# A change to a kernel

A Trainium2 kernel in raw Bass. Each change is traced through the code before it is run; then its result is given, and at the end why.

## The inputs

From the reference program:

~~~python
D_MODEL = 1024
BATCH = 1
SEQ = 256
DEPTH = 2
HEAD_DIM = 64
MIX_WIDTH = D_MODEL
N_HEADS_A = (MIX_WIDTH // 2) // (2 * HEAD_DIM)
DV_A = 2 * HEAD_DIM
N_HEADS_B = (MIX_WIDTH // 2) // HEAD_DIM
DILATED_PATTERNS = ((128, 1), (512, 4), (2048, 16))
N_HEADS_C = (MIX_WIDTH // 2) // HEAD_DIM
MOBA_BLOCK = 256
MOBA_TOPK = 3
MOBA_Q_CHUNK = 16
N_HEADS_D = (MIX_WIDTH // 2) // HEAD_DIM
FORGET_BIAS_INIT = 4.0
Q_BLOCK = 128
NUM_BUCKETS = 32
MAX_DISTANCE = 128
N_BIAS_HEADS = max(N_HEADS_A + N_HEADS_B, N_HEADS_C)
D_FF = -(-8 * D_MODEL // (3 * 256)) * 256
LN_EPS = 1e-5
DEEPNORM_ALPHA = (2 * DEPTH) ** 0.25
DEEPNORM_BETA = (8 * DEPTH) ** -0.25
ATTN_SCALE = HEAD_DIM ** -0.5
AB_SIZES = [N_HEADS_A * 2 * HEAD_DIM, N_HEADS_A * 2 * HEAD_DIM, N_HEADS_A * DV_A,
            N_HEADS_B * HEAD_DIM, N_HEADS_B * HEAD_DIM, N_HEADS_B * HEAD_DIM]
CD_SIZES = [N_HEADS_C * HEAD_DIM] * 3 + [N_HEADS_D * HEAD_DIM] * 3 + [N_HEADS_D]
IN_AB = sum(AB_SIZES)
TOP_K = 2
def setup_inputs(seed=0):
    out = dict(first_inputs(seed))
    for name, value in second_inputs(seed + 1).items():
        if name != "x":
            out[name + "_2"] = value
    return out
def setup_inputs(seed=0):
    import zlib
    import numpy as np
    out = dict(_drawn_inputs(seed))
    spreads = {}
    factors = {'diff_subln_g': 27.407,
     'conv_ln_b_2': 5.718,
     'lru_b_r_2': 8.0,
     'lru_b_i_2': 8.0,
     'b_group_2': 10.112,
     'b_expert_2': 13.875,
     'g_ple_2': 6.911,
     'conv_dw_b_2': 3.276}
    for name, (base, spread) in spreads.items():
        noise = np.random.default_rng([zlib.crc32(name.encode()), seed]).standard_normal(out[name].shape)
        drawn = base * np.exp(spread * noise) if base else spread * noise
        out[name] = jnp.asarray(drawn.astype(out[name].dtype))
    for name, factor in factors.items():
        out[name] = (out[name] * factor).astype(out[name].dtype)
    return out
~~~

## The kernel

This version passes the check below. Parts that the changes do not touch are left out, as marked.

~~~python
import math
from contextlib import ExitStack
import numpy as np
import concourse.bass as bass
from concourse import mybir
from concourse.alu_op_type import AluOpType as ALU
ACT = mybir.ActivationFunctionType
F32 = mybir.dt.float32
F32R = mybir.dt.float32r
I32 = mybir.dt.int32
AX_X = mybir.AxisListType.X
P = 128
T = 256
TT = T // P
D = 1024
# ... lines 16 to 24 left out
LAMBDA_INIT = 0.8 - 0.6 * math.exp(0.0)
# ... lines 26 to 39 left out
VECS = [("b_ada", 96), ("ln_g", 32), ("ln_b", 32), ("subln_g", 1), ("conv_w", CT * CONV_W),
# ... lines 41 to 50 left out
V_AT, QK_AT, WO_AT, FF_AT, LAYER_UNITS = 0, 4, 12, 16, 49
# ... lines 52 to 54 left out
def fi_at(layer, g, part):
    return LAYER_UNITS * layer + FF_AT + (2 * g + part if g < 2 else 28 + part if g == 10 else 5 + 3 * (g - 2) + part)
def fo_at(layer, g):
    return LAYER_UNITS * layer + FF_AT + (4 + 3 * g if g < 8 else 22 + g)
# ... lines 59 to 67 left out
STAGED = 8
# ... lines 69 to 93 left out
def build(nc, a, out):
    ctx = ExitStack()
    with ctx:
        base = (nc.sbuf_base + 31) // 32 * 32
        def at(name, kb, shape, dt=F32):
            return nc.alloc_sbuf_tensor_at(name, shape, dt, offset=base + int(kb * 1024))
        def sem(name):
            return ctx.enter_context(nc.semaphore(name))
# ... lines 102 to 112 left out
        ln_rows = at("ln_rows", 136, [P, 2, D])
# ... lines 114 to 121 left out
        x_tm = at("x_tm", 178, [P, TT, D])
        resid = at("resid_tm", 186, [P, TT, D])
# ... lines 124 to 126 left out
        added_in = at("added_in", 195.5, [16, 384])
# ... lines 128 to 131 left out
        arena = at("arena", 112, [P, 8192])
# ... lines 133 to 159 left out
        small = kept("small", [P, 64])
# ... lines 161 to 172 left out
        f_x, f_e, f_z, f_w = (f_rows[:, i, :] for i in (4, 5, 6, 7))
        PU, PL = CONV_W - 1, LRU_W - 1
        u_pad = arena2[:, 0:CT * (PU + T)].rearrange("p (n t) -> p n t", t=PU + T)
        l_pad = arena2[:, 1144:1144 + CT * (PL + T)].rearrange("p (n t) -> p n t", t=PL + T)
        lru_g = arena2[:, 2180:2180 + 1024].rearrange("p (n t) -> p n t", t=T)
# ... lines 178 to 186 stand in the diff
        gate_s = arena[:, 22 * T:24 * T].rearrange("p (n t) -> p n t", t=T)
        blk_w = cb[:, :].rearrange("p (g n j) -> p g n j", g=2, n=CT)
        xe_t = arena2[:, 0:1024].rearrange("p (k c) -> p k c", k=KT)
        hot_s = arena2[:, 1024:1280].rearrange("p (a e c) -> p a e c", a=TT, e=2)
# ... lines 191 to 211 left out
        staged = [at(f"staged{n}", STAGED_AT[n], [P, UNIT]) for n in range(STAGED)]
        w2_at = [at("w2_even", 0, [P, 8192])[:], arena[:]]
# ... lines 214 to 225 left out
        def loads_so_far(k):
            return sum(slot_of(n) == slot_of(k) for n in range(k + 1))
        def raw(k):
            return w_raw[:, slot_of(k), 0, :]
        def w_lo(k):
# ... lines 231 to 251 stand in the diff
        score_mm, score_rd, exp_done = sem("score_mm"), sem("score_rd"), sem("exp_done")
        prob_ready, pt_mm, pt_copied, o_mm = (sem(n) for n in ("prob_ready", "pt_mm", "pt_copied", "o_mm"))
        head_squared, head_std, head_scaled, head_t, head_whole = (sem(n) for n in (
            "head_squared", "head_std", "head_scaled", "head_t", "head_whole"))
# ... lines 256 to 258 left out
        lam_sum, lam_exp, lru_abs = sem("lam_sum"), sem("lam_exp"), sem("lru_abs")
        drv_gate, drv_ready = sem("drv_gate"), sem("drv_ready")
        g_out, g_in = sem("g_out"), sem("g_in")
        rows_in, x_new = sem("rows_in"), sem("x_new")
        y_half, moments_ready, ln_std, ln_shift, normed, normed_t, ln_whole = (sem(n) for n in (
            "y_half", "moments_ready", "ln_std", "ln_shift", "normed", "normed_t", "ln_whole"))
# ... lines 265 to 282 left out
        diag_used = [sem("diag_used0"), sem("diag_used1")]
# ... lines 284 to 296 left out
            "s_ready", "sg_ready", "gat0", "gat1", "gat0_c", "gat1_c"))
        up1, up3, silu_e, act_ready, actt_mm, actt_c = (sem(n) for n in (
            "up1", "up3", "silu_e", "act_ready", "actt_mm", "actt_c"))
        sgt_mm, sgt_c, y0_mm, y1_mm, y0_c, y1_c, scattered = (sem(n) for n in (
# ... lines 301 to 306 stand in the diff
            return vec[:, VEC_AT[name] + i:VEC_AT[name] + i + n]
        ITEMS = ([(0, (2 * i, 2 * i + 1)) for i in range(4)] + [(1, (m,)) for m in range(8, MAPS)],
                 [(1, (m,)) for m in range(MAPS)])
        ITEM_OF = [{m: n for n, (_, maps) in enumerate(items) for m in maps} for items in ITEMS]
# ... lines 311 to 325 left out
        def convolve(eng, nce, tiles, taps, between):
            for t in range(CONV_W):
                between(t)
                for k, j in enumerate(tiles):
                    if t:
                        eng.wait_ge(taps, 2 * (t - 1) + k + 1)
                        ins = nce.scalar_tensor_tensor(conv[:, j, :], u_pad[:, j, t:t + T],
                                                       V("conv_w", j * CONV_W + t), conv[:, j, :], ALU.mult, ALU.add)
                    else:
                        ins = nce.tensor_scalar(conv[:, j, :], u_pad[:, j, 0:T], V("conv_w", j * CONV_W),
                                                V("conv_b", j), ALU.mult, ALU.add)
# ... lines 337 to 339 left out
        def _(sp):
# ... lines 341 to 343 left out
            def load_unit(k):
# ... lines 345 to 347 left out
                sp.dma_start(raw(k), a["units"][k]).then_inc(w_loaded[slot_of(k)], 16)
            def stage(n):
                sp.dma_start(staged[n][:], a["ada"][ADA_ORDER[n]]).then_inc(staged_in[n], 16)
# ... lines 351 to 357 left out
            small_loads(((table_in[:], a["table"]), (hot_in[:], a["hot"]), (added_in[:], a["added"]),
                         (vec[:], a["vecs"]), (cst[:], a["consts"])), consts_in)
            for n in range(4):
                stage(n)
# ... lines 362 to 372 stand in the diff
                         (w_route[:], a["w_route"]), (fsmall[0:8, 0:1], a["forget_b"]),
                         (fsmall[:, 1:9], a["head_rows"]), (x_tm[:], a["x_rows"])), later_in)
            for k in range(SLOTS, Z_AT + SLOTS2):
                load_unit(k)
# ... lines 377 to 413 left out
        @block.gpsimd
        def _(pool):
            seq = [0]
            def link(ins):
# ... lines 418 to 426 stand in the diff
                    pool.dma_start(aring[:, n % ARING, :], a["ada"][ADA_ORDER[n]]).then_inc(a_loaded[n % ARING], 16)
            def gate_row(q):
                pool.wait_ge(drv_gate, q + 1)
                with nc.allow_non_contiguous_dma(reason="a column of gates to a row"):
                    pool.dma_start(bass.AP(gate_rows.tensor, q * D, [[1, P], [P, KT]]), drv[:, q, 0, :]).then_inc(g_out, 16)
                pool.wait_ge(g_out, 16 * (q + 1))
                pool.dma_start(g_of(q)[0][:], bass.AP(gate_rows.tensor, q * D, [[0, P], [1, D]])).then_inc(g_in, 16)
# ... lines 434 to 466 stand in the diff
            nc.gpsimd.memset(l_pad[:, :, 0:PL], 0.0).then_inc(pad_zero, 1)
            pool.wait_ge(x_new, 6)
            gate_row(3)
            pool.wait_ge(ada_done, ADA_PIECES)
            link(nc.gpsimd.memset(cb[:], 0.0))
            for g, name in enumerate(("w_r", "w_i")):
# ... lines 473 to 482 stand in the diff
            pool.dma_start(b_route, a["b_route"]).then_inc(rc_in, 16)
        @block.tensor
# ... lines 485 to 494 stand in the diff
                for n, (tile, col, bank) in enumerate(parts):
                    wait_high(n, tile)
                    mm(psum[:, bank, :], high(tile, tok), w_hi(k)[:, col:col + 512],
                       start=first and bank not in begun, stop=False, skip_group_check=True)
                    begun.add(bank)
                    mm(psum[:, bank, :], high(tile, tok), w_lo(k)[:, col:col + 512], start=False, stop=False,
                       skip_group_check=True)
                for n, (tile, col, bank) in enumerate(parts):
                    wait_low(n, tile)
                    ins = mm(psum[:, bank, :], low(tile, tok), w_hi(k)[:, col:col + 512], start=False,
# ... lines 505 to 523 left out
            def to_heads(layer, j, s):
# ... lines 525 to 532 left out
                for kt in range(KT):
                    mm(half(j % 2, s), w_hi(k)[:, at_(kt)], h_hi[:, kt, :], start=kt == 0 and s == 0, stop=False,
                       skip_group_check=True)
                    mm(half(j % 2, s), w_lo(k)[:, at_(kt)], h_hi[:, kt, :], start=False, stop=False, skip_group_check=True)
                for kt in range(KT):
                    ins = mm(half(j % 2, s), w_hi(k)[:, at_(kt)], h_lo[:, kt, :], start=False, stop=kt == KT - 1,
# ... lines 539 to 615 left out
            def from_heads(layer, j, t):
                k = LAYER_UNITS * layer + WO_AT + j
                weights(k)
                if j == 0 and t == 0:
                    pe.wait_ge(qk_taken, 8 * layer + 8)
                def high_in(n, tile):
                    pe.wait_ge(o_high, o_event(layer, tile))
                def low_in(n, tile):
                    pe.wait_ge(o_low, o_event(layer, tile))
                ins = to_tokens(k, [(2 * j + s, 1024 * s + 512 * c, 2 * t + c) for s in range(2) for c in range(2)], t,
                                lambda i, tok: o_hi[:, i, tok], lambda i, tok: o_lo[:, i, tok], j == 0, j == 3,
                                high_in, low_in)
                if t == 1:
                    ins.then_inc(unit_done, 1)
                elif j == 3:
                    ins.then_inc(y_half, 1)
            def normed_tiles(q, t):
                for c in range(2):
                    pe.wait_ge(normed, 4 * q + 2 * t + c + 1)
                    if t:
                        pe.wait_ge(ln_whole, 4 * q + c + 1)
                    for k in range(4):
                        ins = nc.tensor.transpose(psum[:, 6 + c, k * P:(k + 1) * P],
                                                  resid[:, t, (4 * c + k) * P:(4 * c + k + 1) * P], ident)
                    ins.then_inc(normed_t, 1)
            def to_gates(layer, g, part, t):
                if part == 0 and g >= 2:
                    pe.wait_ge(gated, 22 * layer + half_no(g - 1 if g > 2 else 0, t) + 1)
                k = fi_at(layer, g, part)
                ins = from_h(k, part, t, fi_bank(g, t), layer, 2 * layer)
                if t == 1:
                    ins.then_inc(unit_done, 1)
                elif part == 1:
                    ins.then_inc(fi_half, 1)
# ... lines 650 to 684 left out
            def to_features(k, outs, version, order=range(KT), as_they_come=False):
                weights(k)
                w = lambda part, kt, s: part[:, kt * 256 + s * P:kt * 256 + (s + 1) * P]
                if as_they_come:
                    for n, kt in enumerate(order):
                        high(version, n, True)
                        for i, part_w in enumerate((w_hi(k), w_lo(k))):
# ... lines 692 to 694 left out
                else:
                    for s in range(2):
                        for kt in range(KT):
                            mm(outs[s], w(w_hi(k), kt, s), h_hi[:, kt, :], start=kt == 0 and s == 0, stop=False,
                               skip_group_check=True)
                            mm(outs[s], w(w_lo(k), kt, s), h_hi[:, kt, :], start=False, stop=False, skip_group_check=True)
                for n, kt in enumerate(order if as_they_come else range(KT)):
                    low(version, n, as_they_come)
                    for s in range(2):
                        ins = mm(outs[s], w(w_hi(k), kt, s), h_lo[:, kt, :], start=False, stop=n == KT - 1,
# ... lines 705 to 712 left out
            mm(psum[0:16, 2, 0:384], table_in[:], hot_in[:], start=True, stop=True).then_inc(bias_mm, 1)
            for layer in range(DEPTH):
# ... lines 715 to 741 left out
                from_heads(layer, 0, 0)
# ... lines 743 to 749 left out
                from_heads(layer, 1, 0)
# ... lines 751 to 756 left out
                from_heads(layer, 2, 0)
                outputs(layer, item[12])
                outputs(layer, item[13])
                probs_t(layer, item[14])
                probs_t(layer, item[15])
                pe.wait_ge(score_rd, MAPS * layer + MAPS)
# ... lines 763 to 777 stand in the diff
                to_gates(layer, 1, 0, 1)
                act_tiles(layer, 0)
                to_gates(layer, 1, 1, 1)
                for g in range(2, GROUPS):
# ... lines 782 to 784 left out
                    to_gates(layer, g, 0, 0)
                    to_gates(layer, g, 0, 1)
                    act_tiles(layer, g - 1)
                    to_gates(layer, g, 1, 0)
                    to_gates(layer, g, 1, 1)
# ... lines 790 to 803 left out
            def convolve_tile(k):
                pe.wait_ge(bank_free, 8)
                for t in range(CONV_W):
                    pe.wait_ge(diag_ready[k], t + 1)
                    ins = mm(half(k, 0), diag[k][:, t % DIAGS[k], :], u_pad[:, 2 + k, t:t + T],
                             start=t == 0, stop=t == CONV_W - 1)
                    ins.then_inc(diag_used[k], 1)
# ... lines 811 to 951 left out
        def _(act):
            Id, Cp = ACT.Identity, ACT.Copy
            def A(out_ap, in_ap, func, **kw):
                return nc.scalar.activation(out_ap, in_ap, func, **kw)
# ... lines 956 to 963 left out
            def split(k):
                if k >= PHASED:
                    return
                act.wait_ge(w_loaded[slot_of(k)], 16 * loads_so_far(k))
                A(w_hi(k), raw(k), Cp).then_inc(w_hi_ready, 1)
            def table_of_sqrt():
                A(small[:, 62:63], eps_ln, ACT.Sqrt)
            eps_ln, eps_rms = small[:, 60:61], small[:, 61:62]
# ... lines 972 to 975 left out
            def first_h(p):
                act.wait_ge(scale_ready, p + 1)
                act.wait_ge(x_in, 16)
                for kt in (2 * p, 2 * p + 1):
                    A(h_whole_at[:, kt, :], x_first[:, kt, :], Id, scale=small[:, kt:kt + 1],
                      bias=ada[:, 0, kt:kt + 1]).then_inc(h_first, 1)
# ... lines 982 to 997 stand in the diff
            def value(layer, t, c):
                if layer and t == 0:
                    act.wait_ge(v_half, c + 1)
                else:
                    act.wait_ge(unit_done, LAYER_UNITS * layer + V_AT + 2 + c + 1)
                A(val[:, t, c * 512:(c + 1) * 512], psum[:, 2 * t + c, :], Cp).then_inc(v_taken, 1)
            def take_qk(layer, j):
# ... lines 1005 to 1009 left out
            def exps(layer, m):
                act.wait_ge(score_rd, MAPS * layer + m + 1)
                s = score[:, m % 4, :]
                A(s[:, 0:256], s[:, 0:256], ACT.Exp, scale=-1.0, bias=mins[:, m, 0:1], accum_out=den[:, m, 0:1])
                A(s[:, 256:384], s[:, 256:384], ACT.Exp, scale=-1.0, bias=mins[:, m, 1:2],
# ... lines 1015 to 1033 left out
            def take_heads(n):
                act.wait_ge(head_t, n + 1)
                A(o_whole[:, 2 * n:2 * n + 2, :].rearrange("p n t -> p (n t)"), psum[:, 7 - n, :], Cp,
                  scale=small[:, 15:16]).then_inc(head_whole, 1)
# ... lines 1038 to 1057 left out
            def ln_deviation(q, t):
                act.wait_ge(moments_ready, 2 * q + t + 1)
                A(moments[:, t, 2:3], moments[:, t, 1:2], ACT.Sqrt, bias=eps_ln).then_inc(ln_std, 1)
            def ln_normed(q, t):
                act.wait_ge(ln_shift, 2 * q + t + 1)
                for c in range(2):
                    r = resid[:, t, c * 512:(c + 1) * 512]
                    A(r, r, Id, scale=moments[:, t, 3:4], bias=moments[:, t, 4:5]).then_inc(normed, 1)
            def ln_features(q, t):
                act.wait_ge(drv_ready, q + 1)
                for c in range(2):
                    act.wait_ge(normed_t, 4 * q + 2 * t + c + 1)
                    for k in range(4):
                        kt = 4 * c + k
                        ins = A(h_whole_at[:, kt, t * P:(t + 1) * P], psum[:, 6 + c, k * P:(k + 1) * P], Id,
                                scale=drv[:, q, 1, kt:kt + 1], bias=drv[:, q, 2, kt:kt + 1])
                    ins.then_inc(ln_whole, 1)
                    act.wait_ge(ln_whole, 4 * q + 2 * t + c + 1)
                    A(h_hi[:, 4 * c:4 * c + 4, t * P:(t + 1) * P], h_whole_at[:, 4 * c:4 * c + 4, t * P:(t + 1) * P],
                      Cp).then_inc(h_high, 1)
# ... lines 1078 to 1090 left out
            for layer in range(DEPTH):
                u = LAYER_UNITS * layer
                if layer == 0:
                    for c in range(2):
                        for t in range(TT):
# ... lines 1096 to 1102 stand in the diff
                    ln_deviation(1, 0)
                    ln_normed(1, 0)
                    split(u + 2)
                    ln_features(1, 0)
                    ln_deviation(1, 1)
                    ln_normed(1, 1)
                    split(u + 3)
                    ln_features(1, 1)
# ... lines 1111 to 1123 left out
                    A(f_e[0:8, :], f_e[0:8, :], ACT.Exp, scale=-1.0).then_inc(fd_exp, 1)
# ... lines 1125 to 1149 left out
                take_probs(layer, item[15])
                split(u + FF_AT)
                take_pair(layer, 7)
                table_of_sqrt()
                split(u + FF_AT + 1)
# ... lines 1155 to 1165 stand in the diff
                split(u + FF_AT + 4)
                gate(layer, 0, 1)
                split(u + FF_AT + 5)
                act_highs(layer, 0)
                gate(layer, 1, 1)
                split(u + FF_AT + 6)
# ... lines 1172 to 1191 left out
            ln_normed(3, 0)
            ln_deviation(3, 1)
            ln_normed(3, 1)
            for t in range(TT):
                for c in range(2):
                    act.wait_ge(normed_t, 12 + 2 * t + c + 1)
                    for k in range(4):
                        kt = 4 * c + k
                        ins = A(x[:, kt, t * P:(t + 1) * P], psum[:, 6 + c, k * P:(k + 1) * P], Id,
                                scale=V("ln_g", 24 + kt), bias=V("ln_b", 24 + kt))
# ... lines 1202 to 1213 left out
            A(small[:, 28:32], V("lam", 0, 4), ACT.Abs).then_inc(lru_abs, 1)
            act.wait_ge(lru_abs, 1)
            A(small[:, 28:32], small[:, 28:32], ACT.Exp, scale=-1.0).then_inc(lru_abs, 1)
# ... lines 1217 to 1228 left out
            def diagonals(lo, hi):
                for t in range(lo, hi):
                    if t >= DIAGS[1]:
                        act.wait_ge(diag_used[1], t - DIAGS[1] + 1)
                    A(diag[1][:, t % DIAGS[1], :], ident, Cp, scale=V("conv_w", 3 * CONV_W + t)).then_inc(diag_ready[1], 1)
            diagonals(0, DIAGS[1])
            split(WOUT_AT + 2)
            for g in range(2):
                act.wait_ge(gates_mm, g + 1)
                for j in range(CT):
                    ins = A((g_r, g_i)[g][:, j, :], half(4 + 2 * g + j // 2, j % 2), ACT.Sigmoid,
                            bias=V("b_i" if g else "b_r", j))
# ... lines 1241 to 1243 left out
            A(g_r, t_a, ACT.Exp, scale=-1.0).then_inc(lru_t, 1)
            for k in range(2):
                if k:
                    diagonals(DIAGS[1], 20)
# ... lines 1248 to 1250 left out
                act.wait_ge(diag_used[k], CONV_W)
                A(conv[:, 2 + k, :], half(k, 0), Id, bias=V("conv_b", 2 + k)).then_inc(conv_done, 1)
# ... lines 1253 to 1258 left out
            for j in range(CT):
                act.wait_ge(conv_norm, 4 + j + 1)
                A(cat[:, j, :], conv[:, j, :], ACT.Silu, scale=V("conv_ln_g", j), bias=V("conv_ln_b", j)).then_inc(cat_ready, 1)
# ... lines 1262 to 1268 left out
            A(small[:, 62:63], eps_ln, ACT.Exp)
# ... lines 1270 to 1277 left out
            A(r_gwork, r_gwork, ACT.Exp).then_inc(route_exp, 1)
            act.wait_ge(route_d, 2)
            A(r_s[:, 6, :], r_s[:, 5, :], ACT.Exp).then_inc(route_exp, 1)
# ... lines 1281 to 1310 left out
            for kt in range(KT):
                act.wait_ge(x_ready, 8 + kt + 1)
                A(g_hi[:, kt, :], x[:, kt, :], Cp, scale=V("g_ple", kt)).then_inc(hi_ready, 1)
# ... lines 1314 to 1333 left out
        def _(dve):
            seq = [0]
            v = nc.vector
            def link(ins):
                seq[0] += 1
                ins.then_inc(dve_seq, 1)
                dve.wait_ge(dve_seq, seq[0])
# ... lines 1341 to 1343 left out
            def piece(n):
                slot = n % 2
                if n < STAGED:
                    src = staged[n][:]
                    dve.wait_ge(staged_in[n], 16)
                else:
                    src = aring[:, slot, :]
                    dve.wait_ge(a_loaded[slot], (n - STAGED) // 2 * 16 + 16)
                for t in range(2):
                    w = src[:, t * D:(t + 1) * D]
                    v.tensor_tensor_reduce(out=w, in0=w, in1=cb[:], scale=1.0, scalar=0.0, op0=ALU.mult, op1=ALU.add,
                                           accum_out=ada_raw[:, 2 * slot + t:2 * slot + t + 1]).then_inc(ada_sum, 1)
                dve.wait_ge(ada_sum, n * 2 + 2)
                col = 2 * ADA_ORDER[n]
                v.tensor_tensor(ada_cols[:, col:col + 2], ada_raw[:, 2 * slot:2 * slot + 2], V("b_ada", col, 2),
                                ALU.add).then_inc(ada_done, 1)
            def pieces(lo, hi):
                for n in range(lo, hi):
                    piece(n)
            def split(k):
                if k >= PHASED:
                    return
                dve.wait_ge(w_hi_ready, k + 1)
                v.tensor_tensor(w_lo(k), raw(k), w_hi(k).bitcast(F32), ALU.subtract).then_inc(w_split, 1)
# ... lines 1368 to 1371 left out
            def derive(q):
                dve.wait_ge(ada_done, (20, 32, 44)[q])
                layer, sc, sh = ((0, 4, 3), (1, 1, 0), (1, 4, 3))[q]
                part = lambda n: ada[:, layer, 8 * n:8 * n + 8]
                link(stt(drv[:, q, 1, :], part(sc), 1.0, V("ln_g", 8 * q, 8), ALU.add, ALU.mult))
                link(stt(drv[:, q, 2, :], part(sc), 1.0, V("ln_b", 8 * q, 8), ALU.add, ALU.mult))
                v.tensor_tensor(drv[:, q, 2, :], drv[:, q, 2, :], part(sh), ALU.add).then_inc(drv_ready, 1)
# ... lines 1379 to 1391 left out
            link(v.memset(small[:, 60:61], LN_EPS))
            link(v.memset(small[:, 61:62], RMS_EPS))
            dve.wait_ge(bias_mm, 1)
            dve.wait_ge(consts_in, CONSTS)
            stt(added_in[:], psum[0:16, 2, 0:384], -1.0, added_in[:], ALU.mult, ALU.add).then_inc(bias_row, 1)
            dve.wait_ge(silu_c, 17)
            def first_scale(p):
                pieces(2 * p, 2 * p + 2)
                dve.wait_ge(ada_done, 2 * p + 2)
                v.tensor_scalar(small[:, 2 * p:2 * p + 2], ada[:, 0, 8 + 2 * p:10 + 2 * p], 1.0, None,
                                ALU.add).then_inc(scale_ready, 1)
            def first_low(p):
                for kt in (2 * p, 2 * p + 1):
                    dve.wait_ge(h_high, kt + 1)
                    v.tensor_tensor(h_lo[:, kt, :], h_whole_at[:, kt, :], h_hi[:, kt, :].bitcast(F32),
                                    ALU.subtract).then_inc(h_low, 1)
            first_scale(0)
            first_scale(1)
# ... lines 1410 to 1428 stand in the diff
            link(v.tensor_scalar(small[:, 15:16], V("subln_g"), 1.0 - LAMBDA_INIT, None, ALU.mult))
            split(6)
            def head_operand(hd):
                if hd >= 2:
                    dve.wait_ge(score_mm, MAPS + 8 + hd - 1)
                v.tensor_scalar(f_vh[hd % 2], f_v, fsmall[:, 1 + hd:2 + hd], None, ALU.mult).then_inc(fd_head, 1)
            def shift(layer, m):
                n = MAPS * layer + m
# ... lines 1437 to 1449 left out
            def normalise(layer, i):
# ... lines 1451 to 1458 left out
                else:
                    s1, m0 = score[:, m % 4, :], maps[0]
                    link(v.reciprocal(den[:, m0:m + 1, :], den[:, m0:m + 1, :]))
                    link(v.tensor_scalar(den[:, m, :], den[:, m, :], small[:, 14:15], None, ALU.mult))
# ... lines 1463 to 1475 left out
            def heads_low(n):
                dve.wait_ge(o_high, n + 1)
                v.tensor_tensor(o_lo[:, 2 * n:2 * n + 2, :], o_whole[:, 2 * n:2 * n + 2, :],
                                o_hi[:, 2 * n:2 * n + 2, :].bitcast(F32), ALU.subtract).then_inc(o_low, 1)
            def pair_low(layer, tile):
                b = (7, 7, 6, 7)[tile - 4] if layer == 0 else 6 + tile % 2
                dve.wait_ge(o_high, o_event(layer, tile))
                v.tensor_tensor(o_lo[:, tile, :], half(b, 0), o_hi[:, tile, :].bitcast(F32), ALU.subtract).then_inc(o_low, 1)
# ... lines 1484 to 1496 left out
            def ln_residual(q, t):
# ... lines 1498 to 1503 left out
                if q:
                    dve.wait_ge(x_new, 2 * q - 2 + t + 1)
# ... lines 1506 to 1509 left out
                for c in range(2):
                    dve.wait_ge(dve_seq, at_ + c + 1)
                    stt(resid[:, t, cols[c]], x_tm[:, t, cols[c]], ALPHA, tmp[:, cols[c]], ALU.mult, ALU.add).then_inc(dve_seq, 1)
                for c in range(2):
                    dve.wait_ge(dve_seq, at_ + 2 + c + 1)
                    v.bn_stats(stats[:, t, c, :], resid[:, t, cols[c]]).then_inc(dve_seq, 1)
                seq[0] = at_ + 6
                dve.wait_ge(dve_seq, seq[0])
                v.bn_aggr(moments[:, t, 0:2], stats[:, t, :, :].rearrange("p c n -> p (c n)")).then_inc(moments_ready, 1)
# ... lines 1519 to 1521 left out
                stt(moments[:, t, 4:5], moments[:, t, 0:1], -1.0, moments[:, t, 3:4], ALU.mult, ALU.mult).then_inc(ln_shift, 1)
            def ln_low(q, t):
                for c in range(2):
                    n = h_event(q, t, c)
# ... lines 1526 to 1531 stand in the diff
                                ALU.mult).then_inc(gated, 1)
            def act_lows(layer, g):
                dve.wait_ge(act_high, GROUPS * layer + g + 1)
                v.tensor_tensor(act_ring[:, g % 3, 1, :], psum[:, 6 + g % 2, :], act_ring[:, g % 3, 0, :].bitcast(F32),
                                ALU.subtract).then_inc(act_low, 1)
# ... lines 1537 to 1560 left out
            for layer in range(DEPTH):
                u = LAYER_UNITS * layer
                if layer == 1:
                    ln_residual(1, 0)
                    ln_scale(1, 0)
                    ln_low(1, 0)
                    split(u + 2)
                    ln_residual(1, 1)
                    ln_scale(1, 1)
# ... lines 1570 to 1583 stand in the diff
                        forget_step(4 + 2 * j)
                if layer == 0:
                    dve.wait_ge(bias_in, 16)
                else:
                    dve.wait_ge(x_new, 4)
                for m in range(12):
                    beat(layer, m)
# ... lines 1591 to 1598 stand in the diff
                    if layer == 1 and m < 5:
                        forget_step(7 + m)
                item = ITEM_OF[layer]
                shift(layer, 12)
                normalise(layer, item[11])
# ... lines 1604 to 1606 left out
                pair_low(layer, 4)
                normalise(layer, item[12])
                if layer == 1:
                    head_operand(6)
                    head_operand(7)
# ... lines 1612 to 1637 stand in the diff
                ln_low(q, 1)
                gated_up(layer, 0, 0)
                gated_up(layer, 1, 0)
                split(u + FF_AT + 4)
                gated_up(layer, 0, 1)
                split(u + FF_AT + 5)
                act_lows(layer, 0)
                gated_up(layer, 1, 1)
                split(u + FF_AT + 6)
                at_ = 20 if layer == 0 else 44
                for g in range(2, GROUPS - 1):
# ... lines 1649 to 1652 left out
                    if n:
                        piece(at_)
                    split(k + 4)
                    act_lows(layer, g - 1)
                    if n > 1:
# ... lines 1658 to 1663 stand in the diff
                    gated_up(layer, g, 1)
                k = fi_at(layer, GROUPS - 1, 0)
                split(k + 3)
                act_lows(layer, GROUPS - 2)
                split(k + 4)
                gated_up(layer, GROUPS - 1, 0)
                gated_up(layer, GROUPS - 1, 1)
                if layer == 0:
                    derive(1)
# ... lines 1673 to 1682 left out
            def low_parts(version, src, tiles=range(KT), before=0):
                for n, kt in enumerate(tiles):
                    dve.wait_ge(hi_ready, 8 * version + before + n + 1)
                    v.tensor_tensor(h_lo[:, kt, :], src[:, kt, :], h_hi[:, kt, :].bitcast(F32), ALU.subtract).then_inc(lo_ready, 1)
# ... lines 1687 to 1692 left out
            def times_gain(src, gain, dst, signal):
                for kt in range(KT):
                    stt(dst[:, kt, :], src[:, kt, :], V(gain, kt), rstd[:], ALU.mult, ALU.mult).then_inc(signal, 1)
# ... lines 1696 to 1701 left out
            log1p(small[:, 28:32], small[:, 32:36], small[:, 36:40], small[:, 40:44])
            link(v.tensor_scalar(small[:, 20:24], V("lam", 0, 4), -1.0, 0.0, ALU.mult, ALU.max))
            link(stt(small[:, 20:24], small[:, 40:44], 2.0, small[:, 20:24], ALU.mult, ALU.add))
            link(v.tensor_scalar(small[:, 20:24], small[:, 20:24], 8.0, None, ALU.mult))
# ... lines 1706 to 1715 left out
            for j in range(CT):
                for t in range(LRU_W):
                    w = V("lru_w", j * LRU_W + t)
                    if t:
                        ins = stt(lru_x[:, j, :], l_pad[:, j, t:t + T], w, lru_x[:, j, :], ALU.mult, ALU.add)
                    else:
                        ins = v.tensor_scalar(lru_x[:, j, :], l_pad[:, j, 0:T], w, V("lru_b", j), ALU.mult, ALU.add)
# ... lines 1723 to 1728 left out
            for j in range(CT):
                ins = v.tensor_scalar(t_a[:, j, :], g_r[:, j, :], small[:, 20 + j:21 + j], None, ALU.mult)
# ... lines 1731 to 1759 left out
            tiles = lambda ap, n: ap.unsqueeze(1).to_broadcast([P, TT, n])
            along = lambda ap, n: ap.unsqueeze(2).to_broadcast([P, TT, n])
# ... lines 1762 to 1773 left out
            v.tensor_tensor(r_gwork, gl, along(S(0), NG), ALU.subtract).then_inc(route_d, 1)
            link(v.tensor_scalar(r_pen, r_ghot, -1.0, 1e30, ALU.add, ALU.mult))
            for t in range(TT):
                link(v.tensor_tensor(r_el[:, t, :].rearrange("p (g e) -> p g e", g=NG),
                                     el[:, t, :].rearrange("p (g e) -> p g e", g=NG),
                                     r_pen[:, t, :].unsqueeze(2).to_broadcast([P, NG, EPG]), ALU.add))
# ... lines 1780 to 1782 left out
            v.tensor_tensor(S(5), S(4), S(3), ALU.subtract).then_inc(route_d, 1)
# ... lines 1784 to 1810 left out
            slots4 = rc[:, RC_SLOT:RC_SLOT + CAP].unsqueeze(1).to_broadcast([P, 2, CAP])
            def choose(first):
                for t in range(TT):
                    rank = r_rank[:, t, first].unsqueeze(2).to_broadcast([P, 2, CAP])
# ... lines 1815 to 1821 left out
            with dve.Fori(0, rounds) as r:
                with dve.Fori(0, PAIRS) as p:
# ... lines 1824 to 1826 left out
                    for t in range(TT):
                        gates = r_gate[:, t, bass.ds(p * 2, 2)].unsqueeze(2).to_broadcast([P, 2, CAP])
# ... lines 1829 to 1831 left out
                    choose(bass.ds(p * 2 + 2, 2)).then_inc(s_ready, 1)
# ... lines 1833 to 1842 left out
            def split_pg(j):
                dve.wait_ge(pg_hi_ready, j + 1)
                v.tensor_tensor(pg_lo[:, j, :], pg_in(j), pg_hi[:, j, :].bitcast(F32), ALU.subtract).then_inc(pg_split, 1)
# ... lines 1846 to 1850 left out
            for kt in range(KT):
                dve.wait_ge(x_ready, 8 + kt + 1)
                v.tensor_scalar(g_lo32[:, kt, :], x[:, kt, :], V("g_ple", kt), None, ALU.mult).then_inc(g_whole, 1)
            for kt in range(KT):
                dve.wait_ge(g_whole, kt + 1)
                dve.wait_ge(hi_ready, 16 + kt + 1)
                v.tensor_tensor(g_lo[:, kt, :], g_lo32[:, kt, :], g_hi[:, kt, :].bitcast(F32), ALU.subtract).then_inc(lo_ready, 1)
# ... lines 1858 to 1874 left out
INPUTS = ["x_t", "x_rows", "c_rows", "table", "vecs", "ada", "units", "ple", "ln_rows", "lam_in", "w_forget", "forget_b",
          "p_t", "w_r", "w_i", "w_route", "b_route", "w1", "w3", "w2"]
def lay_out(i):
# ... lines 1878 to 1896 left out
    for layer, w in enumerate((ab, cd)):
# ... lines 1898 to 1911 left out
    vecs = {
        "b_ada": cols(f["b_ada"]), "ln_g": cols(f["ln_g"]), "ln_b": cols(f["ln_b"]), "subln_g": cols(f["diff_subln_g"]),
# ... lines 1914 to 1923 left out
    laid = {
        "x_t": features(f["x"][0].T), "x_rows": f["x"][0].reshape(TT, P, D).transpose(1, 0, 2),
        "ple": row_units(f["w_ple_2"][0])[0], "ln_rows": np.stack([f["ln_g"], f["ln_b"]], axis=2).reshape(4, 2, D),
# ... lines 1927 to 1939 left out
def kernel(**inputs):
# ... lines 1941 to 1944 left out
    a = {n: nc.dram_tensor(f"in_{n}", v.shape, mybir.dt.from_np(v.dtype), kind="ExternalInput").ap() for n, v in arrays.items()}
    out = nc.dram_tensor("out", (P, KT, T), F32, kind="ExternalOutput").ap()
# ... lines 1947 to 1949 left out
~~~

## The check

Each version is built for the chip and then run in the instruction-level simulator with its race detector on. The run must end, and the outputs must be finite and agree with the reference within bounds. A version can fail by a data race, a semaphore race, a deadlock, NaN or inf, wrong values, a read of memory that it has not written, or a refusal by the build. The simulator fills memory that was never written with NaN and refuses most reads of bytes that still belong to an earlier tile.

## Change 1, to the kernel above

~~~diff
--- before.py
+++ after.py
@@ -178,9 +178,8 @@
         conv = arena2[:, 3204:3204 + 1024].rearrange("p (n t) -> p n t", t=T)
         lru_x = arena2[:, 4228:4228 + 1024].rearrange("p (n t) -> p n t", t=T)
         pt_in = arena2[:, 5252:5252 + 512].rearrange("p (n t) -> p n t", t=T)
-        DIAGS = (16, 8)
-        diag = (h[:].rearrange("p k t -> p (k t)").rearrange("p (n j) -> p n j", j=P),
-                arena[:, 7168:8192].rearrange("p (n j) -> p n j", j=P))
+        DIAGS = (32, 8)
+        diag = (at("diag0", 178, [P, 32, P])[:], arena[:, 7168:8192].rearrange("p (n j) -> p n j", j=P))
         cat = arena[:, 0:2048].rearrange("p (n t) -> p n t", t=T)
         g_r, g_i, t_a, t_b, t_c = (arena[:, 2048 + 1024 * i:3072 + 1024 * i].rearrange(
             "p (n t) -> p n t", t=T) for i in range(5))
@@ -231,21 +230,19 @@
             return w_parts[:, slot_of(k), 0, :]
         def w_hi(k):
             return w_parts[:, slot_of(k), 1, :]
-        POOL_SPLITS = (1, 3)
-        def splits_of_dve(k):
-            return k + 1 - sum(n <= k for n in POOL_SPLITS)
         consts_in = sem("consts_in")
         x_in = sem("x_in")
         later_in = sem("later_in")
         staged_in = [sem(f"staged_in{i}") for i in range(STAGED)]
         w_loaded = [sem(f"w_loaded{i}") for i in range(SLOTS)]
-        w_hi_ready, w_split, pool_split = sem("w_hi_ready"), sem("w_split"), sem("pool_split")
+        w_hi_ready, w_split = sem("w_hi_ready"), sem("w_split")
         unit_done = sem("unit_done")
         a_loaded = [sem(f"a_loaded{i}") for i in range(ARING)]
         ada_sum, ada_done = sem("ada_sum"), sem("ada_done")
         silu_c = sem("silu_c")
         dve_seq, pool_seq = sem("dve_seq"), sem("pool_seq")
-        bias_mm, bias_row, bias_out, bias_in = sem("bias_mm"), sem("bias_row"), sem("bias_out"), sem("bias_in")
+        bias_mm, bias_row, bias_out, bias_copied, bias_in = (sem(n) for n in (
+            "bias_mm", "bias_row", "bias_out", "bias_copied", "bias_in"))
         scale_ready, h_first = sem("scale_ready"), sem("h_first")
         h_high, h_low = sem("h_high"), sem("h_low")
         v_half, v_taken, qk_taken = sem("v_half"), sem("v_taken"), sem("qk_taken")
@@ -301,6 +298,7 @@
             "sgt_mm", "sgt_c", "y0_mm", "y1_mm", "y0_c", "y1_c", "scattered"))
         ple_scaled, next_round = sem("ple_scaled"), sem("next_round")
         out_ready, stored = sem("out_ready"), sem("stored")
+        bias_lines = nc.dram_tensor("bias_lines", (16, 384), F32, kind="Internal").ap()
         scratch = nc.dram_tensor("bias_rows", (16, P, 384), F32, kind="Internal").ap()
         gate_rows = nc.dram_tensor("gate_rows", (4, D), F32, kind="Internal").ap()
         def V(name, i=0, n=1):
@@ -362,11 +360,9 @@
             sp.dma_start(x_first[:], a["x_t"]).then_inc(x_in, 16)
             load_unit(0)
             load_unit(1)
-            stage(4)
-            stage(5)
+            for n in range(4, STAGED):
+                stage(n)
             load_unit(2)
-            stage(6)
-            stage(7)
             load_unit(3)
             load_unit(4)
             small_loads(((lam_in[:], a["lam_in"]), (bias[:, 16, :], a["causal"]), (w_forget[:], a["w_forget"]),
@@ -418,9 +414,6 @@
                 seq[0] += 1
                 ins.then_inc(pool_seq, 1)
                 pool.wait_ge(pool_seq, seq[0])
-            def split(k):
-                pool.wait_ge(w_hi_ready, k + 1)
-                nc.gpsimd.tensor_tensor(w_lo(k), raw(k), w_hi(k).bitcast(F32), ALU.subtract).then_inc(pool_split, 1)
             def pieces(lo, hi):
                 for n in range(lo, hi):
                     pool.wait_ge(ada_done, n - 1)
@@ -434,33 +427,21 @@
             def scale_rows(q):
                 pool.dma_start(ln_rows[:], bass.AP(a["ln_rows"].tensor, 2 * q * D, [[0, P], [1, 2 * D]])).then_inc(rows_in, 16)
                 pool.wait_ge(rows_in, 16 * (q + 1))
-            def new_x(q, t):
-                pool.wait_ge(normed, 4 * q + 2 * t + 2)
-                link(nc.gpsimd.tensor_tensor(x_tm[:, t, :], resid[:, t, :], ln_rows[:, 0, :], ALU.mult))
-                nc.gpsimd.tensor_tensor(x_tm[:, t, :], x_tm[:, t, :], ln_rows[:, 1, :], ALU.add).then_inc(x_new, 1)
-            split(1)
-            pieces(8, 9)
-            split(3)
-            pieces(9, 14)
+            pieces(8, 14)
             gate_row(0)
             pieces(14, 22)
             pool.wait_ge(unit_done, WO_AT + 4)
             scale_rows(0)
-            new_x(0, 0)
-            new_x(0, 1)
             pieces(22, 26)
             gate_row(1)
             pieces(26, 38)
             pool.wait_ge(x_new, 2)
             scale_rows(1)
-            new_x(1, 0)
-            new_x(1, 1)
             gate_row(2)
             pieces(38, 46)
+            pool.wait_ge(x_new, 4)
             pool.wait_ge(unit_done, LAYER_UNITS + WO_AT + 4)
             scale_rows(2)
-            new_x(2, 0)
-            new_x(2, 1)
             pieces(46, 48)
             pool.dma_start(pt_in, a["p_t"]).then_inc(pt_loaded, 16)
             nc.gpsimd.memset(u_pad[:, :, 0:PU], 0.0).then_inc(pad_zero, 1)
@@ -473,10 +454,8 @@
                 for s in range(2):
                     pool.dma_start(blk_w[64 * s:64 * s + 64, g, :, 64 * s:64 * s + 64],
                                    a[name][64 * s:64 * s + 64]).then_inc(blk_in, 16)
-            pool.wait_ge(moments_ready, 8)
+            pool.wait_ge(normed_t, 16)
             for n in range(CONV_W):
-                if n >= DIAGS[0]:
-                    pool.wait_ge(diag_used[0], n - DIAGS[0] + 1)
                 nc.gpsimd.tensor_scalar(diag[0][:, n % DIAGS[0], :], ident, V("conv_w", 2 * CONV_W + n), None,
                                         ALU.mult).then_inc(diag_ready[0], 1)
             pool.dma_start(rc, a["router_consts"]).then_inc(rc_in, 16)
@@ -485,10 +464,7 @@
         def _(pe):
             mm = nc.tensor.matmul
             def weights(k):
-                if k in POOL_SPLITS:
-                    pe.wait_ge(pool_split, POOL_SPLITS.index(k) + 1)
-                else:
-                    pe.wait_ge(w_split, splits_of_dve(k))
+                pe.wait_ge(w_split, k + 1)
             def to_tokens(k, parts, t, high, low, first, done, wait_high, wait_low):
                 tok = slice(t * P, (t + 1) * P)
                 begun = set()
@@ -763,15 +739,15 @@
                 from_heads(layer, 0, 1)
                 outputs(layer, item[14])
                 outputs(layer, item[15])
+                from_heads(layer, 3, 0)
                 from_heads(layer, 1, 1)
-                from_heads(layer, 3, 0)
                 from_heads(layer, 2, 1)
                 from_heads(layer, 3, 1)
                 normed_tiles(2 * layer, 0)
                 to_gates(layer, 0, 0, 0)
                 to_gates(layer, 0, 1, 0)
+                to_gates(layer, 1, 0, 0)
                 normed_tiles(2 * layer, 1)
-                to_gates(layer, 1, 0, 0)
                 to_gates(layer, 1, 1, 0)
                 to_gates(layer, 0, 0, 1)
                 to_gates(layer, 0, 1, 1)
@@ -982,16 +958,18 @@
                 for kt in (2 * p, 2 * p + 1):
                     act.wait_ge(h_first, kt + 1)
                     A(h_hi[:, kt, :], h_whole_at[:, kt, :], Cp).then_inc(h_high, 1)
+            act.wait_ge(bias_row, 1)
+            act.dma_start(bias_lines, added_in[:]).then_inc(bias_out, 16)
             first_h(0)
             first_h(1)
             split(0)
             split(1)
             first_h(2)
+            first_h(3)
             split(2)
-            first_h(3)
+            act.wait_ge(bias_out, 16)
+            act.dma_start(scratch, bass.AP(bias_lines.tensor, 0, [[384, 16], [0, P], [1, 384]])).then_inc(bias_copied, 16)
             split(3)
-            act.wait_ge(bias_row, 1)
-            act.dma_start(scratch, added_in[:].unsqueeze(1).to_broadcast([16, P, 384])).then_inc(bias_out, 16)
             split(4)
             act.wait_ge(lam_sum, 2)
             A(small[:, 12:14], small[:, 10:12], ACT.Exp).then_inc(lam_exp, 1)
@@ -1096,7 +1074,7 @@
                             value(0, t, c)
                         split(u + 5 + c)
                         if c == 0:
-                            act.wait_ge(bias_out, 16)
+                            act.wait_ge(bias_copied, 16)
                             toeplitz = bass.AP(scratch.tensor, P - 1, [[383, P], [384 * P, 16], [1, 256]])
                             act.dma_start(bias[:, 0:16, :], toeplitz).then_inc(bias_in, 16)
                 else:
@@ -1155,11 +1133,11 @@
                 q = 2 * layer
                 ln_deviation(q, 0)
                 ln_normed(q, 0)
+                ln_features(q, 0)
                 split(u + FF_AT + 2)
-                ln_features(q, 0)
                 ln_deviation(q, 1)
+                ln_normed(q, 1)
                 split(u + FF_AT + 3)
-                ln_normed(q, 1)
                 ln_features(q, 1)
                 gate(layer, 0, 0)
                 gate(layer, 1, 0)
@@ -1410,19 +1388,22 @@
             first_low(0)
             first_low(1)
             split(0)
+            split(1)
             first_scale(2)
+            first_scale(3)
             first_low(2)
-            first_scale(3)
             first_low(3)
             split(2)
+            split(3)
+            split(4)
+            pieces(8, 9)
+            split(5)
+            pieces(9, 10)
             dve.wait_ge(later_in, LATER)
             for n in range(2):
                 l0, l1 = lam_in[:, 128 * n:128 * n + 64], lam_in[:, 128 * n + 64:128 * n + 128]
                 v.tensor_tensor_reduce(out=l0, in0=l0, in1=l1, scale=1.0, scalar=0.0, op0=ALU.mult, op1=ALU.add,
                                        accum_out=small[:, 10 + n:11 + n]).then_inc(lam_sum, 1)
-            split(4)
-            pieces(8, 9)
-            split(5)
             dve.wait_ge(lam_exp, 1)
             link(v.tensor_tensor(small[:, 14:15], small[:, 13:14], small[:, 12:13], ALU.subtract))
             link(v.tensor_scalar(small[:, 14:15], small[:, 14:15], -LAMBDA_INIT, None, ALU.add))
@@ -1526,6 +1507,12 @@
                     dve.wait_ge(h_high, n)
                     tiles = (slice(None), slice(4 * c, 4 * c + 4), slice(t * P, (t + 1) * P))
                     v.tensor_tensor(h_lo[tiles], h_whole_at[tiles], h_hi[tiles].bitcast(F32), ALU.subtract).then_inc(h_low, 1)
+            def new_x(q, t):
+                if t == 0:
+                    dve.wait_ge(rows_in, 16 * (q + 1))
+                dve.wait_ge(normed, 4 * q + 2 * t + 2)
+                link(v.tensor_tensor(x_tm[:, t, :], resid[:, t, :], ln_rows[:, 0, :], ALU.mult))
+                v.tensor_tensor(x_tm[:, t, :], x_tm[:, t, :], ln_rows[:, 1, :], ALU.add).then_inc(x_new, 1)
             def gated_up(layer, g, t):
                 dve.wait_ge(silu_done, 22 * layer + half_no(g, t) + 1)
                 v.tensor_tensor(act_tm[:, g % 2, t, :], act_tm[:, g % 2, t, :], psum[:, fi_bank(g, t), 256:512],
@@ -1570,14 +1557,16 @@
                     split(u + 3)
                     ln_low(1, 1)
                     split(u + 4)
+                    new_x(1, 0)
                     split(u + 5)
+                    new_x(1, 1)
                     gate_col(2)
                     split(u + 6)
                     forget_step(2)
                 for j in range(2):
                     split(u + QK_AT + j + 3)
                     if layer == 0:
-                        piece(9 + j)
+                        piece(10 + j)
                     else:
                         piece(36 + j)
                         forget_step(3 + 2 * j)
@@ -1591,8 +1580,8 @@
                     if m % 2:
                         split(u + QK_AT + 2 + m // 2 + 3)
                     elif layer == 0:
-                        piece(11 + m // 2)
-                        if m == 2:
+                        piece(12 + m // 2)
+                        if m == 0:
                             gate_col(0)
                     elif m < 10:
                         piece(38 + m // 2)
@@ -1612,26 +1601,23 @@
                 shift(layer, 14)
                 normalise(layer, item[13])
                 shift(layer, 15)
+                if layer == 0:
+                    piece(18)
                 pair_low(layer, 5)
                 normalise(layer, item[14])
                 normalise(layer, item[15])
                 split(u + WO_AT + 3)
-                if layer == 0:
-                    pieces(17, 19)
-                else:
-                    piece(43)
+                piece(19 if layer == 0 else 43)
                 pair_low(layer, 6)
                 split(u + FF_AT)
+                derive(2 * layer)
                 pair_low(layer, 7)
-                if layer == 0:
-                    piece(19)
-                derive(2 * layer)
-                split(u + FF_AT + 1)
                 q = 2 * layer
                 ln_residual(q, 0)
                 ln_scale(q, 0)
+                split(u + FF_AT + 1)
+                ln_low(q, 0)
                 split(u + FF_AT + 2)
-                ln_low(q, 0)
                 ln_residual(q, 1)
                 ln_scale(q, 1)
                 split(u + FF_AT + 3)
@@ -1658,6 +1644,8 @@
                         piece(at_ + 1)
                     at_ += n
                     split(k + 5)
+                    if g in (2, 3):
+                        new_x(2 * layer, g - 2)
                     if layer == 0 and at_ == 24:
                         gate_col(1)
                     gated_up(layer, g, 0)
~~~

### Trace

1. Hunks in order.
- `DIAGS` becomes (32, 8); `diag[0]` moves from `h` to a new tensor at 178 KiB.
- `POOL_SPLITS`, `splits_of_dve` and `pool_split` go; `bias_copied` is added.
- New DRAM `bias_lines` (16, 384).
- SP: `stage(4..7)` all come before `load_unit(2)`.
- Pool: `split` and `new_x` leave. `pieces(8, 14)` becomes one run, and `x_new >= 4` is waited for before `scale_rows(2)`.
- Pool: the diagonals wait for `normed_t >= 16`, without the `diag_used[0]` waits.
- PE: `weights` waits for `w_split >= k + 1`; `from_heads(3, 0)` and `to_gates(1, 0, 0)` move.
- ACT: the bias goes out in two DMAs; `first_h(3)` moves before `split(2)`; the Toeplitz load waits for `bias_copied`; the first feed-forward LN is reordered.
- DVE: `split(1)` and `split(3)` are added; `split(4)`, `pieces(8, 9)`, `split(5)` and `pieces(9, 10)` now precede the `lam_in` reductions.
- DVE: `new_x` arrives, pieces are renumbered by one, and `derive`, `split` and `ln_low` move.

2. `diag[0]` space. 32 × 128 × 4 B = 16384 B, so it covers 178 to 194 KiB: exactly `x_tm` (178 to 186) and `resid` (186 to 194). `added_in` at 195.5 is clear. Can a tap overwrite a live `resid`? Each `normed_tiles(q, t)` adds 2 to `normed_t`, so 16 means that all transposes of q = 3 are complete. They are the last printed readers of `resid`. `x_tm` is last read by `ln_residual(3, t)`, which those transposes follow through `moments_ready` and `normed`. Whether some late buffer shares 178 to 194 KiB lies in lines left out.

3. Removed `diag_used[0]` waits. If `CONV_W` is at most 32, `n % 32` never reuses a slot. Its value is in a line left out, though `split` code elsewhere gives no hint of a larger one; this stays unproved.

4. Bias DMAs. ACT waits `bias_row >= 1`, then writes `bias_lines` from `added_in`. The second DMA reads `bias_lines` after `act.wait_ge(bias_out, 16)`. The Trainium skill's page on DMA says that two DMAs on one queue are not ordered and that the full completion count is the order; that wait supplies it. The source pattern `[[384, 16], [0, P], [1, 384]]` gives 16 × 128 × 384 elements, the shape of `scratch`, and a source may repeat. The Toeplitz read waits for `bias_copied`. Ordered throughout.

5. `w_split` counts. PE wants `w_split >= k + 1`. The DVE issues splits 0, 1, 2, 3, 4, 5, 6 at the start, then 7 and 8 at `j = 0, 1`. Every unit's split is now on the one engine in order, so the count k + 1 is the right number, provided that the DVE gets through them.

6. Does the DVE get through them? Its `split(k)` begins `dve.wait_ge(w_hi_ready, k + 1)`. The ACT `split(k)` is what adds 1 to `w_hi_ready`. Run both streams.
- ACT: `bias_row` (the DVE raises it before `silu_c`), `first_h(0)`, `first_h(1)`, needing `scale_ready` 1 and 2.
- DVE: `first_scale(0)`, `first_scale(1)`, `first_low(0)`, `first_low(1)`. Both proceed.
- ACT: `split(0)`, `split(1)`: `w_hi_ready` = 2. DVE `split(0)` needs 1 and `split(1)` needs 2: both pass.
- DVE: `first_scale(2)`, `first_scale(3)` give `scale_ready` = 4; ACT runs `first_h(2)`, `first_h(3)`; DVE `first_low(2)`, `first_low(3)` pass.
- ACT: `split(2)`, the bias copy, `split(3)`, `split(4)`: `w_hi_ready` = 5. DVE `split(2)`, `split(3)`, `split(4)` need 3, 4, 5: pass.
- DVE: `pieces(8, 9)` runs piece 8, for which the Pool's DMA needs only `ada_done >= 7`. It passes.

7. The next instruction on each side. ACT, directly after `split(4)`, has `act.wait_ge(lam_sum, 2)`. The DVE, directly after `pieces(8, 9)`, has `split(5)`, which waits for `w_hi_ready >= 6`. Who raises `lam_sum`? Only the printed `tensor_tensor_reduce` pair with `.then_inc(lam_sum, 1)`, which stands after `split(5)` and `pieces(9, 10)` in the new DVE order.

8. Could `w_hi_ready` reach 6 otherwise? ACT's split of unit 5 is `split(u + 5 + c)` with `u = 0`, `c = 0`, inside `for layer in range(DEPTH)`, after the `lam_sum` wait on the same in-order stream. The printed ACT lines from `first_h(0)` to the wait contain splits 0 to 4 only. The early return `if k >= PHASED` cannot apply: unit 5 is a layer-0 QK unit, and `PHASED` must exceed the layer-0 feed-forward units that are split the same way. The removed Pool `split` raised only `pool_split`, so it is no source either.

9. Was the cycle absent before? The old DVE order ran the reductions after `split(2)`, needing only `w_hi_ready >= 3`. So `lam_sum` reached 2 with no need of unit 5, ACT went on to its loop, and the DVE's `split(5)` was met later. The move of the reductions below `split(5)` closes the cycle: DVE waits for ACT's sixth split, ACT waits for the DVE's `lam_sum`.

10. Remaining places. `new_x(0, 0)` waits `rows_in >= 16`: the Pool gets there with `ada_done >= 20` (pieces 0 to 19 precede `derive(0)`) and `unit_done >= 16`. `gate_col(0)` still follows piece 12, now at `m == 0`. `scale_rows(1)` and `scale_rows(2)` wait for `x_new` 2 and 4, so `ln_rows` is not overwritten under a read by `new_x`. `x_tm` and `resid` are read and rewritten on the DVE with waits on `x_new`. At layer 1, `rows_in >= 32` needs `ada_done >= 36`, met if the omitted piece counts total 16 in layer 0. None of this code is reached.

11. Weighing. The `lam_sum` / `w_hi_ready` cycle depends on no timing: both engines stop at it on every schedule, with `w_hi_ready` at 5 and `lam_sum` at 0. It stands near the start, ahead of any possible overlap with `diag[0]`. The forecast is a deadlock.

Verdict before the run: it deadlocks (chance of passing: 3 in 100).

### Result

The version deadlocked.

~~~text
DeadlockException: Deadlock detected!
simulate(): machine quiescent with 56 timeline(s) still parked — deadlock:
  core 0 I-157: parked on SemWait { wait: SyncWait { sync_type: semaphore, id: 118, ant_name: Some("unit_done"), wait_mode: sem_ge_imm, wait_value: Some(5), wait_reg: None }, receive_overhead_ns: 0 }
  core 0 I-510: parked on SemWait { wait: SyncWait { sync_type: semaphore, id: 122, ant_name: Some("ada_done"), wait_mode: sem_ge_imm, wait_value: Some(10), wait_reg: None }, receive_overhead_ns: 8 }
  core 0 I-6192: parked on SemWait { wait: SyncWait { sync_type: semaphore, id: 157, ant_name: Some("lam_sum"), wait_mode: sem_ge_imm, wait_value: Some(2), wait_reg: None }, receive_overhead_ns: 8 }
  core 0 I-7470: parked on SemWait { wait: SyncWait { sync_type: semaphore, id: 116, ant_name: Some("w_hi_ready"), wait_mode: sem_ge_imm, wait_value: Some(6), wait_reg: None }, receive_overhead_ns: 7 }
[cut]
~~~

## Trying a fix

Step 7 found it: I-6192 is ACT's `lam_sum` >= 2, I-7470 the DVE's `w_hi_ready` >= 6 in `split(5)`; the printed message is cut. The repair must raise `lam_sum` before `split(5)`; moving that one line below the reductions suffices, and piece 9 stays early.

~~~diff
--- before.py
+++ after.py
@@ -1398,5 +1398,4 @@
             split(4)
             pieces(8, 9)
-            split(5)
             pieces(9, 10)
             dve.wait_ge(later_in, LATER)
@@ -1405,4 +1404,5 @@
                 v.tensor_tensor_reduce(out=l0, in0=l0, in1=l1, scale=1.0, scalar=0.0, op0=ALU.mult, op1=ALU.add,
                                        accum_out=small[:, 10 + n:11 + n]).then_inc(lam_sum, 1)
+            split(5)
             dve.wait_ge(lam_exp, 1)
             link(v.tensor_tensor(small[:, 14:15], small[:, 13:14], small[:, 12:13], ALU.subtract))
~~~

The reductions need only `later_in` and pieces that the Pool can already load, so ACT passes `lam_sum` and reaches its sixth split, which then frees the DVE. Split order and the `w_split` counts stay. The patch adds no buffer or wait. What remains is the untested rest of the change, among it `diag[0]` at 178 KiB and `to_gates(1, 0, 0)` ahead of `normed_tiles`, whose bank is set in a left-out line. A pass is more likely than not. Chance of passing: 73 in 100.

The patched version passed the check.

The run confirms that `split(5)` alone closed the cycle; the patched version was not run on a chip. The patch cures the fault and gives up only `split(5)` ahead of the reductions; "must raise" is too strict, since moving ACT's `lam_sum` wait below its sixth split would open the cycle too. "need only `later_in`" is too narrow: the reductions also follow `split(4)`, so `w_hi_ready` 5. The try left `fi_bank` open. No other hunk was tested alone.

## Why change 1 failed

The rule comes from the code: two in-order streams stop for good when the increment that each one's wait needs stands behind the other's wait. Before the change the reductions stood above the DVE's `split(5)`, so their signal never depended on ACT's later splits. A chip would hang too (not run).

The trace in hindsight. The forecast was right, by the true cause; steps 6 to 9 decided it and hold. Step 3 rested on the unprinted `CONV_W`, step 8 inferred `PHASED`, and steps 2 and 10 leaned on left-out lines. Step 10 is loose on `resid`: ACT rewrites it too, in `ln_normed`, and PE reads it in `normed_tiles`. The patched version keeps `diag[0]` at 178 and the moved `new_x`, and passed, so the simulator found no fault in either.

To carry over. When work is moved past a wait in one engine's stream, list what that work signals, and check that the engine which must satisfy the wait is not itself stopped on that signal earlier in its own stream.
